# A change to a kernel

A Trainium2 kernel in Tile. Each change is traced through the code before it is run; then its result is given, and at the end why.

## The inputs

From the reference program:

~~~python
D_MODEL = 1024
BATCH = 1
SEQ = 512
DEPTH = 1
CHUNK = 64
PLE_DIM = 256
EPS = 1e-6
D_SGU = 1024
SGU_BLOCK = 128
SGU_HEADS = 8
SGU_HEAD_DIM = D_SGU // SGU_HEADS
D_CONV = 1024
CONV_WIDTH = 31
D_POOL = 1024
POOL_WINDOWS = (2, 4, 8, 16)
POOL_GROUPS = len(POOL_WINDOWS)
POOL_GROUP_DIM = D_POOL // POOL_GROUPS
N_BRANCH = 3
D_IN = 2 * D_SGU + 2 * D_CONV + D_POOL + N_BRANCH * D_MODEL
SPLITS = (2 * D_SGU, 2 * D_SGU + 2 * D_CONV, 2 * D_SGU + 2 * D_CONV + D_POOL)
D_FF = -(-8 * D_MODEL // (3 * 256)) * 256
GDN_HEADS = 4
GDN_DK = 128
GDN_DV = 128
GDN_CONV = 4
ATT_HEADS = 8
ATT_DH = 64
ATT_BAND = 9
REL_CLIP = 128
D_FF_2 = 2816
FFN_CONV = 3
KEY_A = GDN_HEADS * GDN_DK
VAL_A = GDN_HEADS * GDN_DV
WIDTH_B = ATT_HEADS * ATT_DH
IN_SIZES = (KEY_A, KEY_A, VAL_A, VAL_A, GDN_HEADS, GDN_HEADS,
            WIDTH_B, WIDTH_B, WIDTH_B, D_MODEL, D_MODEL)
IN_SPLITS = tuple(sum(IN_SIZES[:i + 1]) for i in range(len(IN_SIZES) - 1))
D_IN_2 = sum(IN_SIZES)
def setup_inputs(seed=0):
    out = dict(first_inputs(seed))
    for name, value in second_inputs(seed + 1).items():
        if name != "x":
            out[name + "_2"] = value
    return out
def setup_inputs(seed=0):
    import zlib
    import numpy as np
    out = dict(_drawn_inputs(seed))
    spreads = {}
    factors = {'g_sgu_v': 3.12,
     'b_sgu_v': 8.0,
     'b_dw': 3.539,
     'b_conv_ln': 7.383,
     'norm_mix_w_2': 8.0,
     'gdn_norm_w_2': 8.0,
     'rel_bias_2': 3.293,
     'norm_ffn_w_2': 17.074,
     'conv_ffn_b_2': 18.206,
     'norm_final_w_2': 7.466}
    for name, (base, spread) in spreads.items():
        noise = np.random.default_rng([zlib.crc32(name.encode()), seed]).standard_normal(out[name].shape)
        drawn = base * np.exp(spread * noise) if base else spread * noise
        out[name] = __import__('jax').numpy.asarray(drawn.astype(out[name].dtype))
    for name, factor in factors.items():
        out[name] = (out[name] * factor).astype(out[name].dtype)
    return out
~~~

## The kernel

This version passes the check below. Parts that the changes do not touch are left out, as marked.

~~~python
from collections import deque
from contextlib import ExitStack
from itertools import cycle
import concourse.bass as bass
import concourse.tile as tile
from concourse import mybir
F32 = mybir.dt.float32
F32R = mybir.dt.float32r
I32 = mybir.dt.int32
AF = mybir.ActivationFunctionType
ALU = mybir.AluOpType
AX = mybir.AxisListType
P = 128
T = 512
D = 1024
NB = 8
NT = 4
DFF = 2816
NF = DFF // P
EPS = 1e-6
TAPS = 31
NEG = -1e30
DH_SCALE = 64 ** -0.5
DK_SCALE = 128 ** -0.5
VEC = {}
# ... lines 26 to 35 left out
NVEC = _col
def build(tc, d, out):
    nc = tc.nc
    root = ExitStack()
    act = nc.scalar
    dve = nc.vector
    pe = nc.tensor
    const = root.enter_context(tc.tile_pool(name="const", bufs=1))
    wp = root.enter_context(tc.tile_pool(name="wp", bufs=1))
    acts = root.enter_context(tc.tile_pool(name="acts", bufs=1))
    small = root.enter_context(tc.tile_pool(name="small", bufs=1))
    dram = root.enter_context(tc.tile_pool(name="dram", bufs=1, space=bass.MemoryType.DRAM))
    S = {}
    ALL = slice(0, T)
    HALVES = (slice(0, T // 2), slice(T // 2, T))
    vec = const.tile([P, NVEC], F32, name="vec")
    gin = const.tile([P, NB], F32, name="gin")
    ident = const.tile([P, P], F32, name="ident")
    ones = const.tile([P, P], F32, name="ones")
    def v(name, i=0):
        o, _ = VEC[name]
        return vec[:, o + i:o + i + 1]
    def blk(pool, tag, bufs, dt=F32, shape=(P, T)):
        return pool.tile(list(shape), dt, tag=tag, bufs=bufs, name=tag)
    def tmp():
        return blk(small, "t", 4)
    def sgt():
        return blk(small, "sg", 3)
    PS = {}
    def open_psum(name, banks):
        if PS:
            PS["stack"].close()
        PS["stack"] = ExitStack()
        PS["pool"] = PS["stack"].enter_context(
            tc.tile_pool(name=name, bufs=1, space=bass.MemoryType.PSUM, reuse_waits="tile"))
        PS["banks"] = banks
        PS["aux"] = "aux"
    def auxps(tag=None):
        tag = tag or PS["aux"]
        return PS["pool"].tile([P, T], F32, tag=tag, bufs=PS["banks"][tag], name=tag)
    def mmps():
        return auxps("mm")
    def acopy(o, i, scale=1.0):
        act.activation(out=o, in_=i, func=AF.Copy, scale=scale)
    def tt(o, a, b, op):
        dve.tensor_tensor(out=o, in0=a, in1=b, op=op)
    def ts(o, a, s1, s2, op0, op1=None):
        if op1 is None:
            dve.tensor_scalar(out=o, in0=a, scalar1=s1, scalar2=None, op0=op0)
        else:
            dve.tensor_scalar(out=o, in0=a, scalar1=s1, scalar2=s2, op0=op0, op1=op1)
    def stt(o, a, s, b, op0, op1):
        dve.scalar_tensor_tensor(out=o, in0=a, scalar=s, in1=b, op0=op0, op1=op1)
    def split(src, hi, lo):
        acopy(hi, src)
        tt(lo, src, hi.bitcast(F32), ALU.subtract)
    def split_scaled(src, g, hi, lo):
        acopy(hi, src, g)
        stt(lo, src, g, hi.bitcast(F32), ALU.mult, ALU.subtract)
    def pair(set_):
        if set_ == "A":
            return blk(acts, "xh", 8, F32R), blk(acts, "xl", 8, F32R)
        return blk(acts, "th", 8, F32R), blk(acts, "tl", 8, F32R)
    class Parts:
        def __init__(self, tiles):
            self.tiles = tiles
        def __getitem__(self, key):
            c = key[1]
            i = c.start // T
            return self.tiles[i][:, c.start - i * T:c.stop - i * T]
    def prep(src, hold=None):
        n = src.shape[-1]
        raw = wp.tile([P, D], F32, tag="raw", bufs=2, name="raw")
# ... lines 109 to 118 left out
        hi = wp.tile([P, D], F32R, tag="whi", bufs=4, name="whi")
        lo = wp.tile([P, D], F32R, tag="wlo", bufs=4, name="wlo")
        split(raw[:, :n], hi[:, :n], lo[:, :n])
        return hi, lo
    def mm3(ps, wh, wl, xh, xl, first, last):
        pe.matmul(ps, wh, xh, start=first, stop=False)
        pe.matmul(ps, wh, xl, start=False, stop=False)
        pe.matmul(ps, wl, xh, start=False, stop=last)
    def bcast_mid(ap2, n):
        return ap2.unsqueeze(1).to_broadcast([ap2.shape[0], n, ap2.shape[1]])
    def bcast_last(ap2, n):
        return ap2.unsqueeze(2).to_broadcast([ap2.shape[0], ap2.shape[1], n])
    def v3(ap2):
        return ap2.rearrange("p (b t) -> p b t", t=P)
    def rsqrt_small(m, shape, out=None, tag=""):
        it = small.tile(shape, I32, tag="rs_i" + tag, bufs=2, name="rs_i")
        y = small.tile(shape, F32, tag="rs_y" + tag, bufs=2, name="rs_y")
        t = small.tile(shape, F32, tag="rs_t" + tag, bufs=2, name="rs_t")
# ... lines 137 to 149 left out
    def rstd_tm(sqs, scale, c=ALL, out=None, tag=""):
        b0, b1 = c.start // P, c.stop // P
        ps = auxps()
        for b in range(b0, b1):
            for i, s in enumerate(sqs):
                pe.matmul(ps[:, b - b0:b - b0 + 1], s[:, b * P:(b + 1) * P], ones[:, 0:1],
                          start=(i == 0), stop=(i == len(sqs) - 1))
        m = small.tile([P, b1 - b0], F32, tag="rs_m" + tag, bufs=2, name="rs_m")
        ts(m, ps[:, :b1 - b0], scale, EPS, ALU.mult, ALU.add)
        return rsqrt_small(m, [P, b1 - b0], out, tag)
    def rowcast(y):
        nb = y.shape[1]
        dg = blk(*S["dg"])
        tt(v3(dg)[:, :nb], bcast_mid(ident, nb), bcast_last(y, P), ALU.mult)
        r = auxps()
        pe.matmul(r[:, :nb * P], ones, dg[:, :nb * P], start=True, stop=True)
        return r[:, :nb * P]
    class SqSum:
        def __init__(self):
            self.acc = None
            self.last = []
        def add(self, src, c=ALL, last=False):
            sq = blk(small, "sq", 3)
            act.activation(out=sq[:, c], in_=src, func=AF.Square)
            if last:
                self.last = [sq]
            elif self.acc is None:
                assert c == ALL
                self.acc = sq
            else:
                tt(self.acc[:, c], self.acc[:, c], sq[:, c], ALU.add)
        def parts(self):
            return [self.acc] + self.last
    steps = []
    bgq = deque()
    def step(fn, chunk=None, bg=2400, hold=None):
        steps.append((chunk, fn, bg, hold))
    def emit():
# ... lines 188 to 191 left out
        LA = 2
# ... lines 193 to 210 left out
    def flush_bg():
        while bgq:
            bgq.popleft()[1]()
    def kchunks(kb):
        kmax = 8 if kb <= 8 else -(-kb // (-(-kb // 8)))
        return [(k0, min(kb, k0 + kmax)) for k0 in range(0, kb, kmax)]
    def linear(name, nbs, kb, xs, consume, bg=2400, tag="mm"):
        for n in nbs:
            st = {}
            for k0, k1 in kchunks(kb):
                def fn(wh, wl, n=n, k0=k0, k1=k1, st=st):
                    if k0 == 0:
                        st["ps"] = auxps(tag)
                    for k in range(k0, k1):
                        xh, xl = xs(k)
                        w = slice((k - k0) * P, (k - k0 + 1) * P)
                        mm3(st["ps"], wh[:, w], wl[:, w], xh, xl, k == 0, k == kb - 1)
                    if k1 == kb:
                        consume(n, st["ps"], ALL)
                step(fn, d[name][n][:, k0 * P:k1 * P], bg)
    def linear_halves(name, nbs, kb, xs, consume, then=None, hold=None):
        held = {}
        for hf, c in enumerate(HALVES):
            order = [(n, k) for n in nbs for k in kchunks(kb)]
            if hf:
                order.sort(key=lambda nk: nk[1])
            for n, (k0, k1) in order:
                def body(n=n, k0=k0, k1=k1, c=c):
                    if k0 == 0:
                        held[n, "ps"] = mmps()
                    ps = held[n, "ps"][:, :T // 2]
                    wh, wl = held[n, k0]
                    for k in range(k0, k1):
                        xh, xl = xs(k)
                        w = slice((k - k0) * P, (k - k0 + 1) * P)
                        mm3(ps, wh[:, w], wl[:, w], xh[:, c], xl[:, c], k == 0, k == kb - 1)
                    if k1 == kb:
                        consume(n, ps, c)
                if hf == 0:
                    def fn(wh, wl, n=n, k0=k0, body=body):
                        held[n, k0] = (wh, wl)
                        body()
                    step(fn, d[name][n][:, k0 * P:k1 * P], hold=hold and hold(n, k0))
                else:
                    step(body)
            if then is not None:
                step(lambda c=c: then(c))
    def linear_tm(name, halves, kb, xs, consume, tag2, between=None):
        for hf in halves:
# ... lines 260 to 262 left out
            for k0, k1 in zip(cuts, cuts[1:]):
                def fn(wh, wl, hf=hf, k0=k0, k1=k1, st=st):
# ... lines 265 to 275 left out
                    if k1 == kb:
                        for tb in range(NT):
                            consume(hf, tb, st["ps"][tb])
                step(fn, d[name][hf][:, k0 * T:k1 * T])
                if between is not None and (hf, k1) == (0, 6):
                    step(between)
    def xa(k):
        return S["A"][k]
    def xb(k):
        return S["B"][k]
    def to_dram(name, src):
        t = dram.tile([P, T], F32, tag=name, name=name)
        nc.sync.dma_start(t, src)
        return t
# ... lines 290 to 292 left out
    def begin():
        open_psum("ps1", {"mm": 5, "aux": 3})
        p1 = S["p1"] = st1.enter_context(tc.tile_pool(name="p1", bufs=1, reuse_waits="tile"))
        nc.sync.dma_start(gin, d["gin"])
        dve.memset(ones, 1.0)
        act.activation(out=small.tile([P, 1], F32, name="warm"), in_=ones[:, :1], func=AF.Gelu_apprx_tanh)
        warm = auxps()
# ... lines 300 to 307 left out
    def x_first(k):
        for i in range(len(S["B"]), min(k + 2, NB)):
            hi, lo = pair("B")
            split_scaled(S["h"][i], gin[:, i:i + 1], hi, lo)
            S["B"].append((hi, lo))
            for n in ((1, 2) if i == 0 else (i + 2,) if i + 2 < NB else ()):
                nc.scalar.dma_start(S["h"][n], d["xT"][n])
        return S["B"][k]
    step(begin)
    def begin2():
        p1 = S["p1"]
        nc.scalar.dma_start(ident, d["ident"])
        for k in range(NB):
            x_first(k)
        ss = SqSum()
        for n in range(NB):
            ss.add(S["h"][n])
        S["Rtm"] = small.tile([P, NT], F32, tag="Rtm", bufs=2, name="Rtm")
        dve.tensor_copy(S["Rtm"], rstd_tm(ss.parts(), 1.0 / D))
        r = blk(small, "R", 1)
        acopy(r, rowcast(S["Rtm"]))
        for n in range(NB):
            t = tmp()
# ... lines 331 to 335 left out
        S["wsT"] = p1.tile([P, 8, P], F32, name="wsT")
        S["bs"] = p1.tile([P, 8, P], F32, name="bs")
# ... lines 338 to 346 left out
    def sgu_v(hf, tb, ps):
        t = blk(S["p1"], "vm", 8)
        act.activation(out=t, in_=ps, func=AF.Gelu_apprx_tanh, scale=S["Rtm"][:, tb:tb + 1])
        S["v"][tb][hf] = t
    linear_tm("w_sv", range(2), 8, x_first, sgu_v, "aux", begin2)
    def sgu_ln():
        mv = small.tile([P, NT, 2], F32, tag="mv", bufs=1, name="mv")
        for tb in range(NT):
            st = small.tile([P, 2, dve.BN_STATS_DIM], F32, tag="bst", bufs=2, name="bst")
            for hf in range(2):
                dve.bn_stats(out=st[:, hf, :], in_=S["v"][tb][hf])
            dve.bn_aggr(out=mv[:, tb, :], in_=st)
        m = small.tile([P, NT], F32, tag="rs_m", bufs=2, name="rs_m")
        ts(m, mv[:, :, 1], EPS, None, ALU.add)
# ... lines 361 to 367 left out
        S["B"] = [None] * NB
    step(sgu_ln)
    def conv_gate(n, ps, c):
        S["csig"] = sgt()
        act.activation(out=S["csig"], in_=ps, func=AF.Sigmoid)
    def conv_a(n, ps, c):
# ... lines 374 to 376 left out
        def first():
            act.activation(out=acc, in_=h, func=AF.Identity, scale=v("w_dw", n * TAPS + TAPS - 1),
                           bias=v("b_dw", n))
        bgq.append((0, first))
        for s in range(1, TAPS):
            def tap(s=s):
                stt(acc[:, s:], h[:, :T - s], v("w_dw", n * TAPS + TAPS - 1 - s), acc[:, s:],
                    ALU.mult, ALU.add)
            bgq.append((640, tap))
        if n == 1:
            def sum0():
                S["cs"] = blk(S["p1"], "cs", 1)
                tt(S["cs"], S["cv"][0], S["cv"][1], ALU.add)
            bgq.append((600, sum0))
        elif n > 1:
            bgq.append((600, lambda: tt(S["cs"], S["cs"], acc, ALU.add)))
    def conv_ln():
        flush_bg()
        mu = auxps()
        pe.matmul(mu, ones, S["cs"], start=True, stop=True)
        ss = SqSum()
        for n in range(NB):
            stt(S["cv"][n], mu, -1.0 / D, S["cv"][n], ALU.mult, ALU.add)
            ss.add(S["cv"][n])
        r = rowcast(rstd_tm(ss.parts(), 1.0 / D))
        for n in range(NB):
            tt(S["cv"][n], S["cv"][n], r, ALU.mult)
# ... lines 404 to 419 left out
    def gate(n, ps, c):
        S["sig"] = sgt()
        act.activation(out=S["sig"], in_=ps, func=AF.Sigmoid)
    S["mg"] = [None] * NB
    def br_a(n, ps, c):
        S["mg"][n] = blk(S["p1"], "vm", 8)
        tt(S["mg"][n], ps, S["sig"], ALU.mult)
    S["pl"] = {}
    def pool_z(n, ps, c):
        gi = n // 2
        w = 2 << gi
        z = blk(S["p1"], "z", 2)
        acopy(z, ps)
        s = z
        for k in range(gi + 1):
            sh = 1 << k
            ns = blk(S["p1"], "s", 2)
            tt(ns[:, sh:], s[:, sh:], s[:, :T - sh], ALU.add)
            acopy(ns[:, :sh], s[:, :sh])
            s = ns
        o, _ = VEC["rec"]
        pl = tmp()
        stt(pl[:, w - 1:], s[:, w - 1:], 1.0 / w, z[:, w - 1:], ALU.mult, ALU.subtract)
        tt(pl[:, :w - 1], s[:, :w - 1], vec[:, o:o + w - 1], ALU.mult)
        tt(pl[:, :w - 1], pl[:, :w - 1], z[:, :w - 1], ALU.subtract)
        hi = blk(S["p1"], "ph", 4, F32R)
        lo = blk(S["p1"], "plo", 4, F32R)
        split(pl, hi, lo)
        S["pl"][n] = (hi, lo)
    def pool_mm(n, ps, c):
        hi, lo = pair("B")
        split_scaled(ps, v("s_pool", n), hi, lo)
        S["B"][n] = (hi, lo)
    def br_c(n, ps, c):
        t = tmp()
        tt(t, ps, S["sig"], ALU.mult)
        tt(S["mg"][n], S["mg"][n], t, ALU.add)
    def pmm(gi):
        return [("w_pool", 2 * gi + i, 2, lambda k, gi=gi: S["pl"][2 * gi + k], pool_mm) for i in range(2)]
    seq = [("w_su", n, 8, xa, sgu_u) for n in range(NB)]
    z = [("w_z", n, 8, xa, pool_z) for n in range(NB)]
    for n in range(NB):
        if n == NB - 1:
            seq += z[0:4]
        seq += [("w_g0", n, 8, xa, gate), ("w_sgu_out", n, 8, xb, br_a)]
    seq += pmm(0) + z[4:6] + pmm(1) + z[6:8] + pmm(2) + [("w_g2", 0, 8, xa, gate)] + pmm(3)
    for n in range(NB):
        if n:
            seq += [("w_g2", n, 8, xa, gate)]
        seq += [("w_pool_out", n, 8, xb, br_c)]
    conv_at = (0, 5, 9, 13, 17, 36, 40, 44)
    for i, (name, n, kb, xs, consume) in enumerate(seq):
        if i in conv_at:
            linear("w_cg", [conv_at.index(i)], 8, xa, conv_gate)
            linear("w_ca", [conv_at.index(i)], 8, xa, conv_a)
        linear(name, [n], kb, xs, consume)
    step(conv_ln)
    S["sg1"] = [None] * NB
    def gate1(n, ps, c):
        S["sg1"][n] = blk(S["p1"], *(("hc", 2), ("z", 2), ("s", 2), ("ph", 4))[n // 2])
        act.activation(out=S["sg1"][n], in_=ps, func=AF.Sigmoid)
    def conv_split():
        for n in range(NB):
            hi, lo = pair("B")
            split(S["cv"][n], hi, lo)
            S["B"][n] = (hi, lo)
    step(conv_split)
    linear("w_g1", range(NB), 8, xa, gate1)
    def br_b(n, ps, c):
        if n == 0:
            S["A"] = [None] * NB
        t = tmp()
        tt(t, ps, S["sg1"][n], ALU.mult)
        tt(t, t, S["mg"][n], ALU.add)
        hi, lo = pair("A")
        split(t, hi, lo)
        S["A"][n] = (hi, lo)
    linear("w_conv_out", range(NB), 8, xb, br_b)
    def load_h():
        st1.close()
        S["hp"] = hp.enter_context(tc.tile_pool(name="hp", bufs=1, reuse_waits="tile"))
        S["pf"] = st2.enter_context(tc.tile_pool(name="pf", bufs=1, reuse_waits="tile"))
        S["dg"] = (S["pf"], "dg", 1)
        for n in range(NB):
            S["h"][n] = blk(S["hp"], "h", 8)
            nc.scalar.dma_start(S["h"][n], d["xT"][n])
        S["p"] = []
        for k in range(2):
            t = tmp()
            nc.scalar.dma_start(t, d["pT"][k])
            hi, lo = blk(S["pf"], "fh", 14, F32R), blk(S["pf"], "fh", 14, F32R)
            split(t, hi, lo)
            S["p"].append((hi, lo))
    step(load_h)
    def post(gname, new):
        def fn(n, ps, c):
            if n == 0:
                S["y"] = {}
                S["ss"] = SqSum()
            if n not in S["y"]:
                S["y"][n] = new()
            acopy(S["y"][n][:, c], ps, v(gname, n))
            S["ss"].add(ps, c)
        return fn
    w_out_post = post("g_mix_post", lambda: blk(S["pf"], "fh", 14))
    S["R"] = None
    def to_ffn(c):
        r = rowcast(rstd_tm(S["ss"].parts(), 1.0 / D, c))
        if c.start == 0:
            S["B"] = [pair("B") for _ in range(NB)]
            S["R"] = blk(small, "R", 1)
            S["ss2"] = SqSum()
            S["ss2"].acc = blk(small, "sq", 3)
        for n in range(NB):
            y, h = S["y"][n][:, c], S["h"][n][:, c]
            tt(y, y, r, ALU.mult)
            tt(h, h, y, ALU.add)
            hi, lo = S["B"][n]
            split_scaled(h, v("g_ffn_pre", n), hi[:, c], lo[:, c])
        for n in range(NB):
            h = S["h"][n][:, c]
            if n == 0:
                act.activation(out=S["ss2"].acc[:, c], in_=h, func=AF.Square)
            else:
                S["ss2"].add(h, c)
        acopy(S["R"][:, c], rowcast(rstd_tm(S["ss2"].parts(), 1.0 / D, c)))
        if c.start:
            S["f"] = [None] * NF
            S["sigs"] = {}
    linear("w_out", range(5), 8, xa, w_out_post)
    linear_halves("w_out", range(5, NB), 8, xa, w_out_post, to_ffn,
                  hold=lambda n, k0: lambda: blk(S["pf"], "fl", 14, F32R))
    S["pd"] = [None] * NB
    def ple_p(n, ps, c):
        t = tmp()
        acopy(t, ps)
        S["pd"][n] = to_dram(f"pd{n}", t)
    linear("w_ple", range(NB), 2, lambda k: S["p"][k], ple_p)
    def f_pair(j, set_):
        if j >= 8:
            return blk(S["pf"], "fh", 14, F32R), blk(S["pf"], "fl", 14, F32R)
        return pair(set_)
    def f_in(n, ps, c):
        R = S["R"][:, c]
        j = n % NF
        if n < NF:
            if j not in S["sigs"]:
                S["sigs"][j] = sgt()
            t = S["sigs"][j][:, c]
            tt(t, ps, R, ALU.mult)
            act.activation(out=t, in_=t, func=AF.Silu)
            tt(t, t, R, ALU.mult)
        else:
            t = tmp()[:, c]
            tt(t, ps, S["sigs"][j][:, c], ALU.mult)
            if S["f"][j] is None:
                S["f"][j] = f_pair(j, "A")
            hi, lo = S["f"][j]
            split(t, hi[:, c], lo[:, c])
    order = [n for j in range(NF) for n in (j, NF + j)]
    linear_halves("w_ffn_in", order[:3], 8, xb, f_in)
    linear("w_ffn_in", order[3:], 8, xb, f_in)
    ffn_post = post("g_ffn_post", lambda: blk(acts, "th", 8))
    S["xd"] = [None] * NB
    def to_ple(c):
        r = rowcast(rstd_tm(S["ss"].parts(), 1.0 / D, c))
        if c.start == 0:
            S["A"] = [pair("A") for _ in range(NB)]
        for n in range(NB):
            y, h = S["y"][n][:, c], S["h"][n][:, c]
            tt(y, y, r, ALU.mult)
            tt(h, h, y, ALU.add)
            hi, lo = S["A"][n]
            split(h, hi[:, c], lo[:, c])
    def hold_ffn(n, k0):
        return (lambda: blk(acts, "tl", 8, F32R)) if n == NB - 1 and k0 < 16 else None
    linear("w_ffn_out", range(NB - 2), NF, lambda k: S["f"][k], ffn_post)
    linear_halves("w_ffn_out", [NB - 2, NB - 1], NF, lambda k: S["f"][k], ffn_post, to_ple, hold_ffn)
    def ple_gate(n, ps, c):
        if n == 0 and c.start == 0:
            S["B"] = [None] * NB
            S["pw"] = {}
            S["ss"] = SqSum()
            S["ss"].acc = blk(small, "sq", 3)
        if n not in S["pw"]:
            S["pw"][n] = blk(S["pf"], "fh", 14)
            nc.sync.dma_start(S["pw"][n], S["pd"][n])
            S["B"][n] = pair("B")
        pw = S["pw"][n][:, c]
        sg = sgt()[:, c]
        act.activation(out=sg, in_=ps, func=AF.Sigmoid)
        h = S["h"][n][:, c]
        tt(sg, sg, pw, ALU.mult)
        tt(h, h, sg, ALU.add)
        hi, lo = S["B"][n]
        split_scaled(h, v("norm_mix_w_2", n), hi[:, c], lo[:, c])
        if n == 0:
            act.activation(out=S["ss"].acc[:, c], in_=h, func=AF.Square)
        else:
            S["ss"].add(h, c)
        if c.stop == T:
            S["xd"][n] = to_dram(f"xd{n}", S["h"][n])
    linear_halves("w_ple_gate", range(3), 8, xa, ple_gate)
    linear("w_ple_gate", range(3, NB), 8, xa, ple_gate)
    st3 = ExitStack()
    def to_second():
        st2.close()
        hp.close()
        open_psum("ps2", {"mm": 2, "g0": 2, "g1": 2, "att": 2})
        PS["aux"] = "g0"
        p = S["p2"] = st3.enter_context(tc.tile_pool(name="p2", bufs=1, reuse_waits="tile"))
        S["dg"] = (p, "GY0", 1)
        S["Rtm"] = small.tile([P, NT], F32, tag="Rtm", bufs=2, name="Rtm")
        dve.tensor_copy(S["Rtm"], rstd_tm(S["ss"].parts(), 1.0 / D))
        S["R"] = blk(small, "R", 1)
        acopy(S["R"], rowcast(S["Rtm"]))
        S["gm"] = p.tile([P, 10, P], F32, name="gm")
        nc.scalar.dma_start(S["gm"], d["gm"])
        S["at"] = [None] * 8
        S["vb"] = [None] * NT
        S["A"] = [pair("A") for _ in range(4)] + [None] * 4
        for ap in sum(S["A"][:4], ()):
            dve.memset(ap[:, :1].bitcast(F32), 0.0)
    step(to_second)
    S["g"] = [None] * 12
    S["l2"] = [None] * 4
    S["gd"] = {}
    def gdn_small(wh, wl):
        PS["aux"] = "g0"
        w16 = S["p2"].tile([P, NB, 16], F32R, name="w16")
        for i, w in enumerate((wh, wl)):
            acopy(w16[:, :, 8 * i:8 * i + 8], w[:, :64].rearrange("p (k e) -> p k e", e=8))
        ps16 = auxps()
        for k in range(NB):
            xh, xl = xb(k)
            pe.matmul(ps16[:16], w16[:, k, :], xh, start=(k == 0), stop=False)
            pe.matmul(ps16[:16], w16[:, k, :], xl, start=False, stop=(k == NB - 1))
        r16 = blk(S["p2"], "GY0", 1)
        acopy(r16[:16], ps16[:16])
        sel = S["p2"].tile([16, 8], F32, name="sel")
        tt(sel, ident[:16, 0:8], ident[:16, 8:16], ALU.add)
        ps = auxps()
        for tb in range(NT):
            pe.matmul(ps[:, tb * 8:tb * 8 + 8], r16[:16, tb * P:(tb + 1) * P], sel, start=True, stop=True)
        G = S["gd"]
        def sm(name, e=4):
            G[name] = S["p2"].tile([P, NT, e], F32, name="gs_" + name)
            return G[name]
        def vv(name):
            o, _ = VEC[name]
            return vec[:, o:o + 16].rearrange("p (b e) -> p b e", e=4)
        pv = sm("pv", 8)
        tt(pv, ps[:, :32].rearrange("p (b e) -> p b e", e=8), bcast_last(S["Rtm"], 8), ALU.mult)
        beta, u, l, dd, g = (sm(x) for x in ("beta", "u", "l", "d", "g"))
        e, z = pv[:, :, 0:4], pv[:, :, 4:8]
        act.activation(out=beta, in_=e, func=AF.Sigmoid)
        tt(z, z, vv("dt_bias_2"), ALU.add)
        stt(e, z, -1.0, z, ALU.mult, ALU.min)
        act.activation(out=e, in_=e, func=AF.Exp)
        ts(u, e, 2.0, None, ALU.add)
        dve.reciprocal(out=u, in_=u)
        tt(u, u, e, ALU.mult)
        tt(dd, u, u, ALU.mult)
        ts(l, dd, 1.0 / 19, None, ALU.mult)
        for c in range(17, 1, -2):
            stt(l, l, 1.0 / c, dd, ALU.add, ALU.mult)
        stt(l, l, 1.0, u, ALU.add, ALU.mult)
        ts(l, l, 2.0, None, ALU.mult)
        stt(l, z, 0.0, l, ALU.max, ALU.add)
        act.activation(out=e, in_=vv("a_log_2"), func=AF.Exp)
        stt(g, l, -1.0, e, ALU.mult, ALU.mult)
        gm = S["gm"]
        pc = auxps()
        gf = g.rearrange("p b e -> p (b e)")
        pe.matmul(pc[:, 0:16], gm[:, 0, :], gf, start=True, stop=True)
        pe.matmul(pc[:, 16:32], ones[:P // 2, :], gf[:P // 2], start=True, stop=True)
        pg = pc[:, 0:16].rearrange("p (b e) -> p b e", e=4)
        Gc, nG, bg, off = (sm(x) for x in ("Gc", "nG", "bg", "off"))
        dve.tensor_copy(Gc, pg)
        ts(nG, pg, -1.0, None, ALU.mult)
        dve.tensor_copy(off, pc[:, 16:32].rearrange("p (b e) -> p b e", e=4))
        tt(bg, Gc, off, ALU.add)
        act.activation(out=bg, in_=bg, func=AF.Exp)
        stt(bg, bg, -1.0, beta, ALU.mult, ALU.mult)
    def gdn_qkv(n, ps, c):
        w = lambda k: v("conv_qkv_w_2", n * 4 + k)
        u = tmp()
        tt(u, ps, S["R"], ALU.mult)
        t = S["g"][n] = blk(S["p2"], "g", 9)
        acopy(t, u, w(3))
        for s in range(1, 4):
            stt(t[:, s:], u[:, :T - s], w(3 - s), t[:, s:], ALU.mult, ALU.add)
        act.activation(out=t, in_=t, func=AF.Silu)
        if n < 4:
            PS["aux"] = f"g{n % 2}"
            sq = blk(S["p2"], f"GZt{n % 2}", 1)
            act.activation(out=sq, in_=t, func=AF.Square)
            y = S["l2"][n] = small.tile([P, NT], F32, name=f"l2_{n}")
            rstd_tm([sq], 1.0, out=y, tag=str(n % 2))
            ts(y, y, DK_SCALE, None, ALU.mult)
    S["zd"] = [None] * 4
    def za(n, ps, c):
        t = sgt()
        tt(t, ps, S["R"], ALU.mult)
        act.activation(out=t, in_=t, func=AF.Silu)
        S["zd"][n] = to_dram(f"zd{n}", t)
    HB = [slice(b * P, (b + 1) * P) for b in range(NT)]
    def gdn_tools(hd):
        PS["aux"] = f"g{hd % 2}"
        def gt(name):
            return blk(S["p2"], f"G{name}{hd % 2}", 1)
        def col(t, b):
            return t[:, b, hd:hd + 1]
        def flip(dst, src):
            ps = auxps()
            for b in range(NT):
                pe.transpose(ps[:, HB[b]], src[:, HB[b]], ident)
            acopy(dst, ps)
        return gt, col, flip
    def sq_norm(hd, x, scale, by=None):
        ss = small.tile([P, NT], F32, tag=f"ss{hd % 2}", bufs=1, name="ss")
        sq = blk(S["p2"], f"Gdec{hd % 2}", 1)
        for b in range(NT):
            act.activation(out=sq[:, HB[b]], in_=x[:, HB[b]], func=AF.Square, accum_out=ss[:, b:b + 1])
        if by is None:
            ts(ss, ss, scale, EPS, ALU.mult, ALU.add)
            return rsqrt_small(ss, [P, NT], tag=str(hd % 2))
        stt(ss, ss, scale, by, ALU.mult, ALU.mult)
        tt(ss, ss, by, ALU.mult)
        ts(ss, ss, EPS, None, ALU.add)
        y = rsqrt_small(ss, [P, NT], tag=str(hd % 2))
        tt(y, y, by, ALU.mult)
        return y
    def gdn_first(hd):
        G, gm = S["gd"], S["gm"]
        q, k, vf = S["g"][hd], S["g"][4 + hd], S["g"][8 + hd]
        B = HB
        gt, col, flip = gdn_tools(hd)
        gb = auxps()
        for b in range(NT):
            pe.matmul(gb[:, B[b]], col(G["g"], b).to_broadcast([P, P]), gm[:, 0, :], start=True, stop=True)
        gam = gt("gam")
        for b in range(NT):
            act.activation(out=gam[:, B[b]], in_=gb[:, B[b]], func=AF.Exp, bias=col(G["off"], b))
        km, vm = gt("km"), gt("vm")
        flip(km, k)
        s = sq_norm(hd, km, 1.0)
        bk, bgk, bv = (small.tile([P, NT], F32, tag=f"{x}{hd % 2}", bufs=1, name=x) for x in ("bk", "bgk", "bv"))
        tt(bv, G["beta"][:, :, hd], s, ALU.mult)
        tt(bk, bv, s, ALU.mult)
        tt(bgk, G["bg"][:, :, hd], s, ALU.mult)
        tt(bgk, bgk, s, ALU.mult)
        gl = small.tile([P, NT], F32, tag=f"gl{hd % 2}", bufs=1, name="gl")
        dve.tensor_copy(gl, v3(gam)[:, :, P - 1])
        kds = small.tile([P, NT], F32, tag=f"kds{hd % 2}", bufs=1, name="kds")
        tt(kds, v3(gb)[:, :, P - 1], G["Gc"][:, :, hd], ALU.subtract)
        act.activation(out=kds, in_=kds, func=AF.Exp)
        dec, dect = gt("dec"), gt("dect")
        stt(v3(dec), v3(gb), -1.0, bcast_mid(gm[:, 1, :], NT), ALU.mult, ALU.add)
        tt(v3(dect), v3(gb), bcast_mid(gm[:, 2, :], NT), ALU.add)
        for b in range(NT):
            act.activation(out=dec[:, B[b]], in_=dec[:, B[b]], func=AF.Exp, bias=col(G["Gc"], b))
        kk = auxps()
        for b in range(NT):
            pe.matmul(kk[:, B[b]], k[:, B[b]], k[:, B[b]], start=True, stop=True)
        for b in range(NT):
            stt(dec[:, B[b]], kk[:, B[b]], bk[:, b:b + 1], dec[:, B[b]], ALU.mult, ALU.mult)
        for b in range(NT):
            act.activation(out=dect[:, B[b]], in_=dect[:, B[b]], func=AF.Exp, bias=col(G["nG"], b))
        kq = auxps()
        for b in range(NT):
            pe.matmul(kq[:, B[b]], k[:, B[b]], q[:, B[b]], start=True, stop=True)
        tt(dect, kq, dect, ALU.mult)
        tt(q, q, gam, ALU.mult)
        flip(vm, vf)
        G[hd] = (dec, dect, gl, kds, km, vm, bgk, bv)
    def gdn_second(hd):
        G, gm = S["gd"], S["gm"]
        q = S["g"][hd]
        B = HB
        gt, col, flip = gdn_tools(hd)
        A, PT, gl, kds, km, vm, bgk, bv = G[hd]
        Z, Zt = gt("Z"), gt("Zt")
        tt(v3(Zt), v3(A), bcast_mid(gm[:, 3, :], NT), ALU.mult)
        tt(v3(Zt), v3(Zt), bcast_mid(ident, NT), ALU.add)
        flip(Z, Zt)
        for lv in range(5):
            yp = auxps()
            for b in range(NT):
                pe.matmul(yp[:, B[b]], A[:, B[b]], Z[:, B[b]], start=True, stop=True)
            Y = gt("Y")
            tt(v3(Y), v3(yp), bcast_mid(gm[:, 4 + lv, :], NT), ALU.mult)
            zp = auxps()
            for b in range(NT):
                pe.matmul(zp[:, B[b]], Zt[:, B[b]], Y[:, B[b]], start=True, stop=True)
# ... lines 815 to 819 left out
        for b in range(NT):
            pe.transpose(v3(tp)[lo, b, lo], v3(Z)[lo, b, lo], ident[lo, lo])
        acopy(v3(Zt)[lo, :, lo], v3(tp)[lo, :, lo])
        yp, zp, Y = auxps(), auxps(), gt("Y")
        for b in range(NT):
            pe.matmul(v3(yp)[lo, b, hi], v3(A)[hi, b, lo], v3(Z)[hi, b, hi], start=True, stop=True)
        dve.tensor_copy(v3(Y)[lo, :, hi], v3(yp)[lo, :, hi])
        for b in range(NT):
            pe.matmul(v3(zp)[lo, b, hi], v3(Zt)[lo, b, lo], v3(Y)[lo, b, hi], start=True, stop=True)
        ts(v3(Z)[lo, :, hi], v3(zp)[lo, :, hi], -1.0, None, ALU.mult)
        Zw = gt("Y")
        for b in range(NT):
            ts(Zw[:, B[b]], Z[:, B[b]], bgk[:, b:b + 1], None, ALU.mult)
            acopy(Z[:, B[b]], Z[:, B[b]], bv[:, b:b + 1])
        wt = auxps()
        for b in range(NT):
            pe.matmul(wt[:, B[b]], km[:, B[b]], Zw[:, B[b]], start=True, stop=True)
        wT = gt("Zt")
        acopy(wT, wt)
        st = None
        W = gt("dec")
        o = gt("gam")
        for b in range(NT):
# ... lines 843 to 846 left out
            u, us, sn = W[:, B[0]], W[:, B[1]], W[:, B[2 + b % 2]]
            dve.tensor_copy(u, pu[:, :P])
            if b < NT - 1:
                acopy(us, pu[:, :P], kds[:, b:b + 1])
                psn = auxps()
                pe.matmul(psn[:, :P], km[:, B[b]], us, start=True, stop=True)
                if b:
                    stt(sn, st, gl[:, b:b + 1], psn[:, :P], ALU.mult, ALU.add)
                else:
                    dve.tensor_copy(sn, psn[:, :P])
            po = auxps()
            pe.matmul(po[:, :P], PT[:, B[b]], u, start=True, stop=(b == 0))
            if b:
                pe.matmul(po[:, :P], q[:, B[b]], st, start=False, stop=True)
            acopy(o[:, B[b]], po[:, :P])
            st = sn
        y = sq_norm(hd, o, 1.0 / P, by=S["l2"][hd])
        for b in range(NT):
            acopy(o[:, B[b]], o[:, B[b]], y[:, b:b + 1])
        zt = gt("Y")
        nc.sync.dma_start(zt, S["zd"][hd])
# ... lines 868 to 872 left out
    def att_qk(n, ps, c):
        S["at"][n] = blk(acts, "xh" if n < 4 else "xl", 8)
        tt(S["at"][n], ps, S["R"], ALU.mult)
    def att_v(hf, tb, ps):
        S["vb"][tb] = blk(S["p2"], "at", 4)
        acopy(S["vb"][tb], ps, S["Rtm"][:, tb:tb + 1])
    def attention():
        st = {}
        def scores(h, qb):
# ... lines 882 to 892 left out
            nm = small.tile([P, 1], F32, tag="nm", bufs=2, name="nm")
            sm = small.tile([P, 1], F32, tag="sm", bufs=2, name="sm")
            dve.reduce_max(out=nm, in_=z[:, :n], axis=AX.X, negate=True)
            act.activation(out=z[:, :n], in_=z[:, :n], func=AF.Exp, bias=nm, accum_out=sm)
            dve.reciprocal(out=sm, in_=sm)
            ts(z[:, :n], z[:, :n], sm, None, ALU.mult)
            return z
        def values(h, qb, z):
# ... lines 901 to 904 left out
            pt = auxps("att")
            for kb in range(qb + 1):
                c = slice(kb * P, (kb + 1) * P)
                pe.transpose(pt[:, c], z[:, c], ident)
            pT = blk(S["p2"], "ap", 2)
            acopy(pT[:, :n], pt[:, :n])
            po = auxps("att")
            for kb in range(qb + 1):
                pe.matmul(po[pr, :P], S["vb"][kb][:, h * 64:(h + 1) * 64],
                          pT[:, kb * P:(kb + 1) * P], start=(kb == 0), stop=(kb == qb))
            acopy(st["ao"][pr, qb * P:n], po[pr, :P])
            if h % 2 == 1 and qb == NT - 1:
                hi, lo = S["A"][4 + h // 2] = pair("A")
                split(st["ao"], hi, lo)
        prev = None
        for h in range(8):
            for qb in range(NT):
                z = scores(h, qb)
                if prev is not None:
                    values(*prev)
                prev = (h, qb, z)
        values(*prev)
    S["sd"] = [None] * 16
    def gates2(n, ps, c):
        t = sgt()
        tt(t, ps, S["R"], ALU.mult)
        S["sd"][n] = to_dram(f"sd{n}", t)
    def gdn_qkv_steps(hd):
        linear("w_qkv", [hd, 4 + hd, 8 + hd], 8, xb, gdn_qkv)
    def gdn_steps(hd):
        gdn_qkv_steps(hd)
        step(lambda: gdn_first(hd))
        step(lambda: gdn_second(hd))
    linear("w_za", range(4), 8, xb, za)
    step(gdn_small, d["w_ba"][0])
    gdn_steps(0)
    gdn_steps(1)
    for n in range(8):
        linear("w_qkb", [n], 8, xb, att_qk, tag="mm" if n % 4 < 2 else "att")
    linear_tm("w_vb", range(1), 8, xb, att_v, "att")
    step(attention)
    gdn_steps(2)
    gdn_steps(3)
    linear("w_gab", range(16), 8, xb, gates2)
    def load_gate(i):
        sg = blk(S["p2"], "g", 9)
        nc.sync.dma_start(sg, S["sd"][i])
        act.activation(out=sg, in_=sg, func=AF.Sigmoid)
        return sg
    def mix_a(n, ps, c):
        sg = load_gate(n)
        S["mx"] = blk(S["p2"], "g", 9)
        tt(S["mx"], ps, sg, ALU.mult)
    def mix_b(n, ps, c):
        if n == 0:
            S["B"] = [None] * NB
        sg = load_gate(8 + n)
        tt(sg, ps, sg, ALU.mult)
        tt(sg, sg, S["mx"], ALU.add)
        hi, lo = pair("B")
        split(sg, hi, lo)
        S["B"][n] = (hi, lo)
    for n in range(NB):
        linear("w_branch_a", [n], 4, xa, mix_a)
        linear("w_branch_b", [n], 4, lambda k: S["A"][4 + k], mix_b, tag="att")
    hp2 = ExitStack()
    st4 = ExitStack()
    def reload_x():
        st3.close()
        open_psum("ps3", {"mm": 5, "aux": 3})
        S["hp"] = hp2.enter_context(tc.tile_pool(name="hp2", bufs=1, reuse_waits="tile"))
        S["pf"] = st4.enter_context(tc.tile_pool(name="pf2", bufs=1, reuse_waits="tile"))
        for n in range(NB):
            S["h"][n] = blk(S["hp"], "h", 8)
            nc.scalar.dma_start(S["h"][n], S["xd"][n])
        S["dg"] = (S["pf"], "dg", 1)
        S["ss"] = SqSum()
        S["A"] = [None] * NB
        S["f"] = [None] * NF
    step(reload_x)
    def resid(n, ps, c):
        h = S["h"][n][:, c]
        tt(h, ps, h, ALU.add)
        S["ss"].add(h, c, last=(n == NB - 1))
    def resid_split(n, ps, c):
        h = S["h"][n]
        tt(h, ps, h, ALU.add)
        hi, lo = pair("A")
        split_scaled(h, v("norm_ffn_w_2", n), hi, lo)
        S["A"][n] = (hi, lo)
        S["ss"].add(h)
    linear("w_out_2", range(NB), 8, xb, resid_split)
    def up_rows():
        S["R"] = blk(small, "R", 1)
        acopy(S["R"], rowcast(rstd_tm(S["ss"].parts(), 1.0 / D)))
        S["ss"] = SqSum()
    step(up_rows)
    def u_in(n, ps, c):
        w = lambda k: v("conv_ffn_w_2", n * 3 + k)
        u = tmp()
        tt(u, ps, S["R"], ALU.mult)
        t = sgt() if n < NF else tmp()
        act.activation(out=t, in_=u, func=AF.Identity, scale=w(2), bias=v("conv_ffn_b_2", n))
        for s in (1, 2):
            stt(t[:, s:], u[:, :T - s], w(2 - s), t[:, s:], ALU.mult, ALU.add)
        if n < NF:
            S["sig"] = t
            act.activation(out=t, in_=t, func=AF.Silu)
        else:
            tt(t, t, S["sig"], ALU.mult)
            hi, lo = S["f"][n - NF] = f_pair(n - NF, "B")
            split(t, hi, lo)
    linear("w_up_2", order, 8, xa, u_in)
    def finish(c):
        if c.start == 0:
            S["o"] = [tmp() if n % 2 else blk(acts, ("xh", "xl")[n // 2 % 2], 8) for n in range(NB)]
        r = rowcast(rstd_tm(S["ss"].parts(), 1.0 / D, c))
        for n in range(NB):
            t = S["o"][n][:, c]
            stt(t, S["h"][n][:, c], v("norm_final_w_2", n), r, ALU.mult, ALU.mult)
            (nc.sync if n % 2 == 0 else nc.scalar).dma_start(out[n][:, c], t)
        if c.start:
            st4.close()
            hp2.close()
    def hold_last(n, k0):
        tags = cycle(("xh", "xl"))
        return (lambda: blk(acts, next(tags), 8, F32R)) if n == NB - 1 else None
    linear("w_down_2", range(NB - 2), NF, lambda k: S["f"][k], resid)
    linear_halves("w_down_2", [NB - 2, NB - 1], NF, lambda k: S["f"][k], resid, finish, hold_last)
    emit()
    PS["stack"].close()
    root.close()
def _pack(w):
    import numpy as np
    k, n = w.shape
    return np.ascontiguousarray(
        w.reshape(k // P, P, n // P, P).transpose(2, 1, 0, 3).reshape(n // P, P, k))
def _pack_tm(w):
    import numpy as np
    k, n = w.shape
    return np.ascontiguousarray(
        w.reshape(k // P, P, n // T, T).transpose(2, 1, 0, 3).reshape(n // T, P, k // P * T))
def layout(inputs):
    import numpy as np
    g = {k: np.asarray(a) for k, a in inputs.items()}
    a = {}
    a["xT"] = np.ascontiguousarray(g["x"][0].T).reshape(NB, P, T)
    a["pT"] = np.ascontiguousarray(g["p"][0, 0].T).reshape(2, P, T)
    w = g["w_in"][0]
    a["w_su"] = _pack(w[:, 0:1024])
    a["w_sv"] = _pack_tm(w[:, 1024:2048])
    a["w_ca"] = _pack(w[:, 2048:3072])
    a["w_cg"] = _pack(w[:, 3072:4096])
    a["w_z"] = _pack(w[:, 4096:5120])
    a["w_g0"] = _pack(w[:, 5120:6144])
    a["w_g1"] = _pack(w[:, 6144:7168])
    a["w_g2"] = _pack(w[:, 7168:8192])
    for n in ("w_sgu_out", "w_conv_out", "w_pool_out", "w_out", "w_ffn_in", "w_ffn_out", "w_ple", "w_ple_gate"):
        a[n] = _pack(g[n][0])
    a["w_pool"] = np.concatenate([_pack(g["w_pool"][0, i]) for i in range(4)], axis=0)
    w = g["w_in_2"][0]
    a["w_qkv"] = _pack(w[:, 0:1536])
    a["w_za"] = _pack(w[:, 1536:2048])
    a["w_ba"] = np.ascontiguousarray(
        w[:, 2048:2056].reshape(NB, P, 8).transpose(1, 0, 2)).reshape(1, P, 64)
    a["w_qkb"] = _pack(w[:, 2056:3080])
    a["w_vb"] = _pack_tm(w[:, 3080:3592])
    a["w_gab"] = _pack(w[:, 3592:5640])
    a["w_branch_a"] = _pack(g["w_branch_a_2"][0])
    a["w_branch_b"] = _pack(g["w_branch_b_2"][0])
    a["w_out_2"] = _pack(g["w_out_2"][0])
    a["w_up_2"] = _pack(g["w_up_2"][0])
    a["w_down_2"] = _pack(g["w_down_2"][0])
    vec = np.zeros((P, NVEC), np.float32)
    def put(name, x):
        o, n = VEC[name]
        vec[:, o:o + n] = x
    for n in ("b_dw", "g_conv_ln", "b_conv_ln", "s_pool", "g_mix_post", "g_ffn_pre", "g_ffn_post",
              "norm_mix_w_2", "gdn_norm_w_2", "norm_ffn_w_2", "conv_ffn_b_2"):
        put(n, g[n][0].reshape(-1, P).T)
    put("norm_final_w_2", g["norm_final_w_2"].reshape(-1, P).T)
    put("w_dw", g["w_dw"][0, :, 0, :].reshape(TAPS, NB, P).transpose(2, 1, 0).reshape(P, NB * TAPS))
    put("conv_qkv_w_2", g["conv_qkv_w_2"][0].reshape(4, 12, P).transpose(2, 1, 0).reshape(P, 48))
    put("conv_ffn_w_2", g["conv_ffn_w_2"][0].reshape(3, 44, P).transpose(2, 1, 0).reshape(P, 132))
    put("a_log_2", np.tile(g["a_log_2"][0], 4)[None, :])
    put("dt_bias_2", np.tile(g["dt_bias_2"][0], 4)[None, :])
    put("rec", (1.0 / np.arange(1, 17, dtype=np.float32))[None, :])
    a["vec"] = vec
    a["gin"] = np.ascontiguousarray(g["g_mix_pre"][0].reshape(-1, P).T)
    a["wsT"] = np.ascontiguousarray(g["w_sgu_s"][0].transpose(2, 0, 1))
    a["bs"] = np.ascontiguousarray(np.broadcast_to(g["b_sgu_s"][0][None], (P, 8, P)))
# ... lines 1096 to 1114 left out
def program(nc, arrays):
    args = {
        name: nc.dram_tensor(f"in_{name}", a.shape, mybir.dt.from_np(a.dtype), kind="ExternalInput").ap()
        for name, a in arrays.items()
    }
    out = nc.dram_tensor("out_0", (NB, P, T), F32, kind="ExternalOutput").ap()
    with tile.TileContext(nc) as tc:
        build(tc, args, out)
def kernel(**inputs):
    import numpy as np
    import concourse.bacc as bacc
    from concourse.bass_utils import run_bass_kernel_spmd
    arrays = layout(inputs)
    nc = bacc.Bacc("TRN2", target_bir_lowering=False, num_devices=1)
    program(nc, arrays)
    r = run_bass_kernel_spmd(nc, [{f"in_{k}": a for k, a in arrays.items()}], core_ids=[0])
    y = r.results[0]["out_0"].reshape(D, T)
    return np.ascontiguousarray(y.T).reshape(1, T, D)
~~~

## The check

Each version is built for the chip and then run in the instruction-level simulator with its race detector on. The run must end, and the outputs must be finite and agree with the reference within bounds. A version can fail by a data race, a semaphore race, a deadlock, NaN or inf, wrong values, a read of memory that it has not written, or a refusal by the build. The simulator fills memory that was never written with NaN and refuses most reads of bytes that still belong to an earlier tile. Tile gives a tile its slot at its first write; tiles of one tag take their slots in the order in which the code first writes them, while other ready work may be reordered; a deadlock over slots is found when the kernel is built. The race detector takes semaphore waits and drains, with what follows from them, as order. Queue order serves between TensorE's matmuls and transposes, except in the row-tile case below; on another engine it does not order a compute instruction's write after an earlier compute instruction's read, whatever the distance. It also counts as data races, when nothing orders them, two engines on one PSUM bank and 32-partition quadrant, reads included; two matmuls from different row tiles of one tiling mode into one bank and quadrant; and two Pool instructions in which different Q7 cores both read or both write the same 16 partitions, the cores being counted from each operand's start partition. A wait on an engine's compute instruction covers its earlier compute instructions. Most reads of SBUF or PSUM bytes last written under another tensor's name are refused, padding included.

## Change 1, to the kernel above

~~~diff
--- before.py
+++ after.py
@@ -522,7 +522,7 @@
             S["ss"].add(ps, c)
         return fn
     w_out_post = post("g_mix_post", lambda: blk(S["pf"], "fh", 14))
-    S["R"] = None
+    S["R_todo"] = {}
     def to_ffn(c):
         r = rowcast(rstd_tm(S["ss"].parts(), 1.0 / D, c))
         if c.start == 0:
@@ -542,7 +542,7 @@
                 act.activation(out=S["ss2"].acc[:, c], in_=h, func=AF.Square)
             else:
                 S["ss2"].add(h, c)
-        acopy(S["R"][:, c], rowcast(rstd_tm(S["ss2"].parts(), 1.0 / D, c)))
+        S["R_todo"][c.start] = lambda: acopy(S["R"][:, c], rowcast(rstd_tm(S["ss2"].parts(), 1.0 / D, c)))
         if c.start:
             S["f"] = [None] * NF
             S["sigs"] = {}
@@ -559,7 +559,10 @@
         if j >= 8:
             return blk(S["pf"], "fh", 14, F32R), blk(S["pf"], "fl", 14, F32R)
         return pair(set_)
+    def rows_due(c):
+        S["R_todo"].pop(c.start, lambda: None)()
     def f_in(n, ps, c):
+        rows_due(c)
         R = S["R"][:, c]
         j = n % NF
         if n < NF:
@@ -629,10 +632,12 @@
         PS["aux"] = "g0"
         p = S["p2"] = st3.enter_context(tc.tile_pool(name="p2", bufs=1, reuse_waits="tile"))
         S["dg"] = (p, "GY0", 1)
-        S["Rtm"] = small.tile([P, NT], F32, tag="Rtm", bufs=2, name="Rtm")
-        dve.tensor_copy(S["Rtm"], rstd_tm(S["ss"].parts(), 1.0 / D))
-        S["R"] = blk(small, "R", 1)
-        acopy(S["R"], rowcast(S["Rtm"]))
+        def rows():
+            S["Rtm"] = small.tile([P, NT], F32, tag="Rtm", bufs=2, name="Rtm")
+            rstd_tm(S["ss"].parts(), 1.0 / D, out=S["Rtm"])
+            S["R"] = blk(small, "R", 1)
+            acopy(S["R"], rowcast(S["Rtm"]))
+        S["R_todo"][0] = rows
         S["gm"] = p.tile([P, 10, P], F32, name="gm")
         nc.scalar.dma_start(S["gm"], d["gm"])
         S["at"] = [None] * 8
@@ -719,6 +724,7 @@
             ts(y, y, DK_SCALE, None, ALU.mult)
     S["zd"] = [None] * 4
     def za(n, ps, c):
+        rows_due(c)
         t = sgt()
         tt(t, ps, S["R"], ALU.mult)
         act.activation(out=t, in_=t, func=AF.Silu)
@@ -994,12 +1000,11 @@
         S["A"][n] = (hi, lo)
         S["ss"].add(h)
     linear("w_out_2", range(NB), 8, xb, resid_split)
-    def up_rows():
-        S["R"] = blk(small, "R", 1)
-        acopy(S["R"], rowcast(rstd_tm(S["ss"].parts(), 1.0 / D)))
-        S["ss"] = SqSum()
-    step(up_rows)
     def u_in(n, ps, c):
+        if n == 0:
+            S["R"] = blk(small, "R", 1)
+            acopy(S["R"], rowcast(rstd_tm(S["ss"].parts(), 1.0 / D)))
+            S["ss"] = SqSum()
         w = lambda k: v("conv_ffn_w_2", n * 3 + k)
         u = tmp()
         tt(u, ps, S["R"], ALU.mult)
~~~

### Trace

1. The diff, hunk by hunk.
 - `S["R"] = None` becomes `S["R_todo"] = {}`: a Python dict.
 - `to_ffn`: `acopy(S["R"][:, c], rowcast(rstd_tm(...)))` is stored as a lambda under `c.start`. It touches tags `R` (1), `sq` (3), `rs_m`, `rs_*`, `dg` (1) and PSUM `aux` (3).
 - `f_in`: `rows_due(c)` pops and calls that lambda.
 - `to_second`: Rtm and R move into `rows`, stored under key 0. `rstd_tm` now gets `out=S["Rtm"]`, and the copy is gone. Tags: `Rtm` (2), `R` (1), `GY0` (1), PSUM `g0` (2).
 - `za`: `rows_due(c)`.
 - `up_rows` and its step are removed; the same body runs in `u_in` at `n == 0`.

2. Is `S["R"]` ever missing? `emit()` runs after all steps are recorded. `to_ffn` at `c.start == 0` does `S["R"] = blk(small, "R", 1)`, and the first printed use is the lambda in `f_in`. In `begin2`, `r = blk(small, "R", 1)` is a local tile. Parts of `begin2` and `sgu_u` are left out, but until now the key held None there, so a use as a tile was impossible. Closed by the assignment in `to_ffn`.

3. Dict keys by hand. `to_ffn` runs with c=0:256, storing key 0, then with c=256:512, storing key 256; `c` is a function argument, so each lambda keeps its own. `order[:3]` is [0, 22, 1]. Half 0: `f_in(0, ps, 0:256)` pops key 0 and runs it; n=22 and n=1 find nothing. Half 1: the sort on equal (0, 8) is stable, so n=0 is first and pops key 256. The later `linear` calls `f_in` with ALL, whose start is 0; the pop gives the no-op, and both halves of R are written by then. In `to_second` key 0 is set again, and `za(0, ps, ALL)` pops it; za 1 to 3 find nothing. Every entry runs exactly once, before its reader.

4. Does the late lambda read the right sum? It evaluates `S["ss2"].parts()` when called. `ss2` is made only at `c.start == 0` in `to_ffn`. Its accumulator takes `tt(self.acc[:, c], ...)` per half, so columns 0:256 are final after the first call, and the second call only writes 256:512. `rstd_tm` for c=0:256 reads blocks 0 and 1, for 256:512 blocks 2 and 3. The sums equal those of the old position.

5. Can `sq` run out of slots, now that `ss2.acc` lives longer? Three slots: `S["ss"].acc`, `ss2.acc` and one rotating. Through both `to_ffn` calls that is the occupancy it had before, since `ss2.acc` already lived from half 0 to half 1. Afterwards `ple_p` uses only `t`, `f_in` uses `sg` and `t`. The next `sq` first write is in `ffn_post`, after both pops have been issued. No wait can lead back to a later read.

6. PSUM in `f_in`. When the lambda runs, the `mm` bank of n=0 holds its product and stays held until `tt(t, ps, R, ALU.mult)`. The lambda needs two `aux` tiles of three, one for the column sums and one for the row cast. It asks for no `mm` tile, so the held bank blocks nothing it needs. Its matmuls follow n=0's on TensorE and need only `acc`, `dg` and `ones`. The banks are separate tiles, so the ScalarE read of the row cast is not on the bank TensorE goes on with; the Trainium skill's PSUM page puts collisions at bank and quadrant. The chain sums, rsqrt, diagonal, cast, R, product is acyclic.

7. Tag `R`, one slot. The new tile of `to_ffn` is first written by the first lambda. Its predecessor is the `begin2` tile, whose printed use lies in that step. Half 1 writes R[:, 256:512] by ScalarE while VectorE may still read R[:, 0:256]: disjoint bytes, and tracked dependencies cover the rest. The `rows` tile follows the last `f_in` read; the `u_in` tile follows the last reads by `gdn_qkv` and `gates2`. Each predecessor's readers come earlier in code.

8. `dg`. In `f_in` it is `(pf, "dg", 1)`, and `pf` closes only in `to_second`. In `za` it is `GY0` of `p2`; `gdn_small` then takes `GY0` as `r16`, later in code. In `u_in` it is `(pf2, "dg", 1)` from `reload_x`. For nb=2 `rowcast` writes and reads exactly 256 columns, for nb=4 512. Nothing unwritten is read.

9. `rstd_tm(..., out=S["Rtm"])`: is the result really put in `out`? The body of `rsqrt_small` is partly left out. The kernel has another call of this form, `rstd_tm([sq], 1.0, out=y, ...)` in `gdn_qkv`, which ignores the return value and then runs `ts(y, y, DK_SCALE, ...)`, so the printed contract is that `out` carries the result. Shape [P, NT] F32 is the same there. `rowcast(S["Rtm"])` reads four columns, all produced by nb=4. The hidden lines are not guessed at beyond that use.

10. Who reads Rtm or R between `to_second` and `za(0)`? The rest of `to_second` loads `gm`, allocates pairs and writes memsets; it reads neither. The next step is `w_za` n=0, whose matmuls read `xb` only. `gdn_small` (`bcast_last(S["Rtm"], 8)`), `gdn_qkv`, `att_qk`, `att_v` and `gates2` all come later. `S["ss"].acc` sits in `small`, which stays open, and no `sq` tile is made in between. `PS["aux"]` is still `"g0"`, with two slots for the two tiles of `rows`.

11. `u_in`: the first call is n=0 with ALL, since `order[0]` is 0, and it is the only call with n=0. There the condition computes R from the eight `resid_split` squares, then sets a fresh `SqSum`. `resid` in `w_down_2` starts later, so its first `add` with ALL makes the new accumulator. Nothing between `resid_split` and `u_in` uses `S["ss"]`. `PS["aux"]` is `"aux"` after `reload_x`, with three banks.

12. Operands: `acopy` reads PSUM and writes SBUF F32 on ScalarE, and `tt(t, ps, R, ...)` has one PSUM input on VectorE, within the skill's limit of one PSUM tensor input. All start at partition 0. Removing a step may alter how `emit`, partly left out, paces weight loads; its printed frame shows no reliance on step counts, though that cannot be read in full.

13. Weighing. No fault was found. The riskiest new access is the deferred read of `ss2.acc` and the late write of R in `f_in`. It is closed by `S["R_todo"].pop(c.start, lambda: None)()` standing ahead of `R = S["R"][:, c]`, with no `sq` tile made between the second `to_ffn` call and the pops. What remains is the unseen body of `rsqrt_small` under `out`. The forecast is that the version should pass.

Verdict before the run: it passes the check (chance of passing: 94 in 100).

### Result

The version passed the check.

## Why change 1 passed

A near version read memory that it had not written, or went out of bounds:

~~~text
RuntimeError: Attempt to read data for sbuf tensor R_4381 (id: 693) accessed memory that's potentially conflicting with
  - R_302 (line 59, 
~~~

From that version to this one:

~~~diff
--- before.py
+++ after.py
@@ -523,5 +523,5 @@
         return fn
     w_out_post = post("g_mix_post", lambda: blk(S["pf"], "fh", 14))
-    S["R"] = None
+    S["R_todo"] = {}
     def to_ffn(c):
         r = rowcast(rstd_tm(S["ss"].parts(), 1.0 / D, c))
@@ -543,5 +543,5 @@
             else:
                 S["ss2"].add(h, c)
-        S["R_todo"] = lambda: acopy(S["R"][:, c], rowcast(rstd_tm(S["ss2"].parts(), 1.0 / D, c)))
+        S["R_todo"][c.start] = lambda: acopy(S["R"][:, c], rowcast(rstd_tm(S["ss2"].parts(), 1.0 / D, c)))
         if c.start:
             S["f"] = [None] * NF
@@ -560,10 +560,8 @@
             return blk(S["pf"], "fh", 14, F32R), blk(S["pf"], "fl", 14, F32R)
         return pair(set_)
-    def rows_due():
-        if S["R_todo"]:
-            S["R_todo"]()
-            S["R_todo"] = None
+    def rows_due(c):
+        S["R_todo"].pop(c.start, lambda: None)()
     def f_in(n, ps, c):
-        rows_due()
+        rows_due(c)
         R = S["R"][:, c]
         j = n % NF
@@ -640,5 +638,5 @@
             S["R"] = blk(small, "R", 1)
             acopy(S["R"], rowcast(S["Rtm"]))
-        S["R_todo"] = rows
+        S["R_todo"][0] = rows
         S["gm"] = p.tile([P, 10, P], F32, name="gm")
         nc.scalar.dma_start(S["gm"], d["gm"])
@@ -727,5 +725,5 @@
     S["zd"] = [None] * 4
     def za(n, ps, c):
-        rows_due()
+        rows_due(c)
         t = sgt()
         tt(t, ps, S["R"], ALU.mult)
~~~

The riskiest point is that two deferred writes of `R` are pending at once. `linear_halves("w_out", ...)` calls `to_ffn` for columns 0:256 and then 256:512, both before any `f_in`. `S["R_todo"][c.start] = lambda: ...` keeps them under keys 0 and 256. `f_in` runs `rows_due(c)` before `R = S["R"][:, c]`, so half 0 pops key 0 and half 1 pops key 256. The later full-width calls find key 0 empty and read a tile written in both halves.

The near version had one cell: `S["R_todo"] = lambda: ...`. The second `to_ffn` call replaced the first lambda, so the first `f_in` ran only the write of 256:512 and then read 0:256 of the new tile. Those columns still held the earlier tile in the one slot of tag `R`. That matches the message, which refuses a read of `R_4381` as conflicting with `R_302`; the earlier tile is likely the one `begin2` makes with `r = blk(small, "R", 1)`.

The deciding rule, from the checker, is that most reads of SBUF or PSUM bytes last written under another tensor's name are refused, the read of `R` by `f_in` among them. On a chip (not run) the near version would multiply columns 0:256, half of the token columns, by a stale scale.

The trace in hindsight. The forecast was right. Step 3 decided it: it ran the keys 0 and 256 by hand against `order[:3]` and both halves, and found each entry run once before its reader; that is the very point where the near version broke. Step 9 rested on the left-out body of `rsqrt_small` and argued from the `out=y` call in `gdn_qkv`; the pass settles that `out` carries the result here. Step 12 left open how `emit` paces the steps once `up_rows` is gone; the pass settles that for this build too.

To carry over. When a write is deferred into a stored closure, count how many times the storing line runs before the first call and check that no stored write replaces another that has not run (here each has its own key), and that each is run before the reader of those same columns.
